# A change to a kernel

A Trainium2 kernel in Tile. Each change is traced through the code before it is run; then its result is given, and at the end why.

## The inputs

From the reference program:

~~~python
D_MODEL = 1024
BATCH = 1
SEQ = 256
DEPTH = 2
N_A = DEPTH // 2
N_B = DEPTH - N_A
CONV_W = 3
N_HEADS = 8
HEAD_DIM = D_MODEL // N_HEADS
BLOCK = 256
TOPK = 3
Q_CHUNK = 32
ROT_DIM = HEAD_DIM // 4
ROPE_THETA = 500000.0
MEM_LEN = 256
MEM_HEADS = 4
MEM_HEAD_DIM = D_MODEL // MEM_HEADS
D_FF = ((8 * D_MODEL + 3 * 256 - 1) // (3 * 256)) * 256
EPS = 1e-6
kernel_name = "yoco_shortconv_moba_hybrid"
_drawn_inputs = setup_inputs
def setup_inputs(seed: int = 0) -> dict:
    key = jax.random.key(seed)
    ks = jax.random.split(key, 24)
    f32 = jnp.float32
    def w(k, shape, fan_in):
        return jax.random.normal(k, shape, f32) * (fan_in ** -0.5)
    def gain(k, shape):
        return 1.0 + 0.02 * jax.random.normal(k, shape, f32)
    x = jax.random.normal(ks[0], (BATCH, SEQ, D_MODEL), f32)
    mem = jax.random.normal(ks[1], (BATCH, MEM_LEN, D_MODEL), f32)
    offset = jax.random.randint(ks[2], (BATCH, 1), 0, 8192, dtype=jnp.int32)
    positions = offset + jnp.arange(SEQ, dtype=jnp.int32)[None, :]
    return {
        "x": x,
        "mem": mem,
        "positions": positions,
        "norm_mix": gain(ks[3], (DEPTH, D_MODEL)),
        "norm_mem": gain(ks[4], (DEPTH, D_MODEL)),
        "norm_memkv": gain(ks[5], (DEPTH, D_MODEL)),
        "norm_ffn": gain(ks[6], (DEPTH, D_MODEL)),
        "norm_final": gain(ks[7], (D_MODEL,)),
        "conv_w_in": w(ks[8], (N_A, D_MODEL, 3 * D_MODEL), D_MODEL),
        "conv_w": w(ks[9], (N_A, CONV_W, D_MODEL), CONV_W),
        "conv_w_out": w(ks[10], (N_A, D_MODEL, D_MODEL), D_MODEL),
        "kv_norm": gain(ks[11], (D_MODEL,)),
        "w_kv": w(ks[12], (D_MODEL, 2 * D_MODEL), D_MODEL),
        "moba_w_q": w(ks[13], (N_B, D_MODEL, D_MODEL), D_MODEL),
        "moba_w_o": w(ks[14], (N_B, D_MODEL, D_MODEL), D_MODEL),
        "mem_w_q": w(ks[15], (DEPTH, D_MODEL, D_MODEL), D_MODEL),
        "mem_w_kv": w(ks[16], (DEPTH, D_MODEL, 2 * D_MODEL), D_MODEL),
        "mem_w_o": w(ks[17], (DEPTH, D_MODEL, D_MODEL), D_MODEL),
        "ffn_w_gu": w(ks[18], (DEPTH, D_MODEL, 2 * D_FF), D_MODEL),
        "ffn_w_down": w(ks[19], (DEPTH, D_FF, D_MODEL), D_FF),
    }
def setup_inputs(seed=0):
    import zlib
    import numpy as np
    out = dict(_drawn_inputs(seed))
    spreads = {}
    factors = {'norm_mem': 8.0, 'norm_memkv': 8.0, 'norm_ffn': 3.506, 'norm_final': 2.867, 'kv_norm': 8.0}
    for name, (base, spread) in spreads.items():
        noise = np.random.default_rng([zlib.crc32(name.encode()), seed]).standard_normal(out[name].shape)
        drawn = base * np.exp(spread * noise) if base else spread * noise
        out[name] = __import__('jax').numpy.asarray(drawn.astype(out[name].dtype))
    for name, factor in factors.items():
        out[name] = (out[name] * factor).astype(out[name].dtype)
    return out
~~~

## The kernel

This version passes the check below. Parts that the changes do not touch are left out, as marked.

~~~python
import math
from contextlib import ExitStack
import numpy as np
import concourse.bass as bass
import concourse.tile as tile
from concourse import mybir
from concourse._compat import with_exitstack
from concourse.masks import make_identity
F32 = mybir.dt.float32
F32R = mybir.dt.float32r
BF16 = mybir.dt.bfloat16
I32 = mybir.dt.int32
AF = mybir.ActivationFunctionType
OP = mybir.AluOpType
AX = mybir.AxisListType
P = 128
D = 1024
KD = D // P
T = 256
NH = 8
MH = 4
ROT = 32
HR = ROT // 2
DFF = 2816
NP = DFF // 256
EPS = 1e-6
MASKED = -1e30
LAG = 3
ROW_PAIRS = 2
RAWS = 5
WBUFS = 10
HALVES = 8
PAIRS = 4
SLACK = 100
COLD = 4700
HOLD = 300
AMPLE = 2
BANKWISE = 5
class Clock:
    COST = {"act": (50, 0.875), "dve": (67, 1.04), "pool": (460, 0.0)}
    def __init__(self):
        self.free = dict(pe=1300.0, act=0.0, dve=0.0, pool=0.0, dma=0.0)
        self.writes = {}
        self.last = 0.0
        self.table = None
    @property
    def now(self):
        return self.free["pe"]
    @staticmethod
    def span(ap):
        if ap.space == bass.MemoryType.PSUM:
            return ap.tensor.name, 0, 0
        return ap.tensor.name, ap.offset, ap.offset + sum(st * (n - 1) for st, n in ap.ap[1:])
    def ready(self, ap):
        name, a, b = self.span(ap)
        return max((t for c, d, t in self.writes.get(name, ()) if c <= b and a <= d), default=0.0)
    def note(self, engine, ns, outs, ins, latency=140):
        if engine == "pe" and self.now < COLD:
            ns *= 2
        start = max([self.free[engine]] + [self.ready(i) for i in ins])
        self.free[engine] = start + ns
        self.last = start + ns + latency
        for o in outs:
            name, a, b = self.span(o)
            kept = [w for w in self.writes.get(name, ()) if not (a <= w[0] and w[1] <= b)]
            self.writes[name] = kept + [(a, b, self.last)]
class Timed:
    def __init__(self, clock, name, engine):
        self.clock, self.name, self.engine = clock, name, engine
    def __getattr__(self, op):
        call = getattr(self.engine, op)
        def issue(out, *args, **kw):
            extra = [kw[k] for k in ("accum_out",) if kw.get(k) is not None]
            ins = [a for a in list(args) + list(kw.values()) if isinstance(a, bass.AP)]
            fixed, each = self.clock.COST[self.name]
            aps = sum(math.prod(a.shape[1:]) == 1 for a in ins)
            wide = max([math.prod(a.shape[1:]) for a in [out] + ins])
            for func in args:
                if func in (AF.Exp, AF.Silu, AF.Sin) and func != self.clock.table:
                    self.clock.table = func
                    fixed += 1280
            self.clock.note(self.name, fixed + each * wide + 80 * aps, [out] + extra,
                            [a for a in ins if not any(a is e for e in extra)])
            return call(out, *args, **kw)
        return issue
class Side:
    def __init__(self, clock, **free):
        self.clock = clock
        self.open = []
        self.free = {kind: [0.0] * n for kind, n in free.items()}
        self.feed = None
    def start(self, gen):
        item = [0.0, gen, False, False, False]
        self.open.append(item)
        self.step(item, self.clock.last)
        return item
    def step(self, item, last=0.0):
# ... lines 98 to 100 left out
        try:
            self.clock.last = last
            pause = next(item[1])
            item[0] = self.clock.last if pause is None else self.clock.now + pause
            item[4] = pause == 0
        except StopIteration:
            item[2] = True
            self.open.remove(item)
        item[3] = False
    def poll(self):
        for item in sorted(self.open, key=lambda i: i[0]):
            if not item[2] and item[0] <= self.clock.now:
                self.step(item)
        soon = any(self.clock.now <= i[0] <= self.clock.now + HOLD for i in self.open)
        self.feed.pump(soon)
    def others(self, item=None):
        for other in list(self.open):
            if other is not item and not other[2]:
                self.step(other)
    def finish(self, item):
        while not item[2]:
            self.step(item)
            if not item[2] and item[4]:
                self.others(item)
    def hold(self, kind):
        free = self.free[kind]
        while not free or min(free) > self.clock.now:
            yield 0 if not free else min(free) - self.clock.now
        free.remove(min(free))
    def grab(self, kind):
        free = self.free[kind]
        while not free:
            self.others()
        free.remove(min(free))
    def give(self, kind):
        self.free[kind].append(self.clock.last)
class Feed:
    def __init__(self, clock, items, load, high, low):
        self.clock, self.items, self.load, self.high, self.low = clock, items, load, high, low
        self.loaded = self.highs = self.lows = self.taken = self.freed = 0
        self.raw, self.ready = {}, {}
        self.hooks = {}
        self.limit = 5
    def load_to(self, n):
        while self.loaded < min(n, self.limit, len(self.items)):
            for hook in self.hooks.pop(self.loaded, ()):
                hook()
            self.raw[self.loaded] = self.load(self.items[self.loaded])
            self.loaded += 1
    def next_high(self):
        n = self.highs
        assert n - self.freed < WBUFS
        self.clock.free["act"] = max(self.clock.free["act"], self.clock.now)
        self.load_to(n + 1)
        self.ready[n] = self.high(self.items[n], self.raw[n])
        self.highs += 1
    def next_low(self):
        n = self.lows
        self.low(self.items[n], self.raw.pop(n), *self.ready[n])
        self.lows += 1
        self.load_to(self.lows + RAWS)
    def pump(self, soon):
        if soon and sum(it["halves"] for it in self.items[self.taken:self.lows]) >= AMPLE:
            return
        now, free = self.clock.now, self.clock.free
        n = self.lows
        if n < self.highs and free["dve"] <= now + SLACK and self.clock.ready(self.ready[n][0]) <= now + SLACK:
            self.next_low()
        n = self.highs
        if n < self.loaded and n - self.freed < WBUFS and free["act"] <= now + SLACK:
            if self.clock.ready(self.raw[n]) <= now + SLACK:
                self.next_high()
    def split_next(self):
        self.next_high()
        self.next_low()
    def take(self, name):
        n = self.taken
        assert self.items[n]["name"] == name, (name, self.items[n]["name"])
        self.taken += 1
        while self.highs <= n:
            self.next_high()
        while self.lows <= n:
            self.next_low()
        return self.ready.pop(n)
    def free(self, n=1):
        self.freed += n
class Act:
    def __init__(self, side, units):
        self.side, self.units, self.jobs = side, units, {}
    def parts(self, k, c=slice(None)):
        return [self.units[k // 4][:, k % 4, r, c] for r in range(2)]
    def need(self, k, halves=(0, 1)):
        for h in halves:
            for key in ((h, k // 4), (h, ("head", k // 2))):
                for job in self.jobs.pop(key, ()):
                    self.side.finish(job)
    def add_job(self, h, g, job):
        self.jobs.setdefault((h, g), []).append(job)
@with_exitstack
def yoco_kernel(
# ... lines 201 to 205 left out
):
    nc = tc.nc
    inv_freq = [float(np.float32(500000.0 ** (-2.0 * i / ROT))) for i in range(HR)]
    const = ctx.enter_context(tc.tile_pool(name="const", bufs=1))
    raws = ctx.enter_context(tc.tile_pool(name="raws", bufs=RAWS))
    wts = ctx.enter_context(tc.tile_pool(name="wts", bufs=WBUFS))
    acts = ctx.enter_context(tc.tile_pool(name="acts", bufs=8))
    halves = ctx.enter_context(tc.tile_pool(name="halves", bufs=HALVES))
    gains = ctx.enter_context(tc.tile_pool(name="gains", bufs=1))
    small = ctx.enter_context(tc.tile_pool(name="small", bufs=4))
    pairs = ctx.enter_context(tc.tile_pool(name="pairs", bufs=PAIRS))
    feat = ctx.enter_context(tc.tile_pool(name="feat", bufs=2))
    ps_acc = ctx.enter_context(tc.tile_pool(name="ps_acc", bufs=4, space=bass.MemoryType.PSUM))
    ps_gu = ctx.enter_context(tc.tile_pool(name="ps_gu", bufs=2, space=bass.MemoryType.PSUM))
    ps_tp = ctx.enter_context(tc.tile_pool(name="ps_tp", bufs=2, space=bass.MemoryType.PSUM))
    ctx.enter_context(tc.manual_schedule())
    clock = Clock()
    vector, scalar, pool = (Timed(clock, n, e) for n, e in
                            (("dve", nc.vector), ("act", nc.scalar), ("pool", nc.gpsimd)))
    side = Side(clock, tp=2, gu=2, half=HALVES, pair=PAIRS)
    def acc_tile(name):
        return ps_acc.tile([P, 512], F32, tag="acc", name=name)
    def gu_tile(name):
        return ps_gu.tile([P, 2, T], F32, tag="gu", name=name)
    def tp_tile(name):
        return ps_tp.tile([P, 4, P], F32, tag="tp", name=name)
    def half_tile(name, shape=(P, 512)):
        side.grab("half")
        return held_half(name, shape)
    def held_half(name, shape=(P, 512)):
        return halves.tile(list(shape), F32, tag="half", name=name)
    def new_act(name):
        return Act(side, [acts.tile([P, 4, 2, T], F32R, tag="unit", name=f"{name}_{g}") for g in range(2)])
    def unit_f32(name, shape):
        return acts.tile(shape, F32, tag="unit", name=name)
    def tok(h):
        return slice(h * P, (h + 1) * P)
    def bank(b):
        return slice(b * 512, (b + 1) * 512)
    def mm(o, l, r, start, stop, ns):
        nc.tensor.matmul(o, l, r, start=start, stop=stop)
        clock.note("pe", ns, [o], [l, r], 200)
    def transpose(o, i):
        nc.tensor.transpose(o, i, ident[:i.shape[0], :i.shape[0]])
        clock.note("pe", 109, [o], [i], 200)
    def mm3(o, a, b, start, stop):
        ns = 0.4167 * math.prod(b[0].shape[1:]) + 2
        mm(o, a[0], b[1], start, False, ns)
        side.poll()
        mm(o, a[1], b[0], False, False, ns)
        side.poll()
        mm(o, a[0], b[0], False, stop, ns)
    def load(dst, src):
        nc.sync.dma_start(dst, src)
        clock.free["dma"] = max(clock.free["dma"], clock.now + 1100)
        clock.note("dma", 1.43 * math.prod(dst.shape[1:]), [dst], [], 900)
    def row_plan(name, w, c0, gain=None, pieces=1, halves=1):
        return [dict(name=f"{name}_{k}", src=w[k * P:(k + 1) * P, c0:c0 + D], a=1, b=D,
                     gain=None if gain is None else (gain, k), pieces=pieces if k < 2 else 1,
                     halves=halves) for k in range(KD)]
    def col_plan(name, w, c0):
        return [dict(name=f"{name}_{g}", src=w[g * 512:(g + 1) * 512, c0:c0 + T], a=4, b=T, gain=None, pieces=1,
                     halves=2) for g in range(2)]
    def load_chunk(it):
        raw = raws.tile([P, it["a"], it["b"]], F32, tag="raw", name=f"raw_{it['name']}")
        src = it["src"].rearrange("(a p) n -> p a n", p=P)
        n = it["b"] // it["pieces"]
        for i in range(it["pieces"]):
            load(raw[:, :, i * n:(i + 1) * n], src[:, :, i * n:(i + 1) * n])
        return raw
    def split(hi, lo, src):
        scalar.copy(hi, src)
        vector.tensor_sub(lo, src, hi)
    def chunk_pieces(it):
        n = it["b"] // it["pieces"]
        return [slice(i * n, (i + 1) * n) for i in range(it["pieces"])]
    def split_high(it, raw):
        hi = wts.tile([P, it["a"], it["b"]], F32R, tag="hi", name=f"hi_{it['name']}")
        lo = wts.tile([P, it["a"], it["b"]], F32R, tag="lo", name=f"lo_{it['name']}")
        for c in chunk_pieces(it):
            if it["gain"] is None:
                scalar.copy(hi[:, :, c], raw[:, :, c])
            else:
                scalar.activation(hi[:, :, c], raw[:, :, c], AF.Copy, scale=gain_col(*it["gain"]))
        return hi, lo
    def split_low(it, raw, hi, lo):
        for c in chunk_pieces(it):
            if it["gain"] is None:
                vector.tensor_sub(lo[:, :, c], raw[:, :, c], hi[:, :, c])
            else:
                vector.scalar_tensor_tensor(lo[:, :, c], raw[:, :, c], gain_col(*it["gain"]), hi[:, :, c],
                                            op0=OP.mult, op1=OP.subtract)
    def ffn_steps():
        steps, n = [], 0
        for jp in range(NP):
            steps.append(("gu", jp))
            while jp >= ROW_PAIRS and n < min(jp - 2, NP - LAG):
                steps.append(("down", n))
                n += 1
        return steps, list(range(n, NP))
    def ffn_plan(l):
        steps, last = ffn_steps()
        plan = []
        for kind, jp in steps + [("down", jp) for jp in last]:
            if kind == "gu":
                plan += col_plan(f"wg{l}_{jp}", ffn_w_gu[l], jp * T)
                plan += col_plan(f"wu{l}_{jp}", ffn_w_gu[l], DFF + jp * T)
            else:
                for k in (2 * jp, 2 * jp + 1):
                    plan.append(dict(name=f"wd{l}_{k}", src=ffn_w_down[l][k * P:(k + 1) * P, :], a=1, b=D,
                                     gain=None, pieces=1, halves=2))
        return plan
    def q_plan(l):
        return [it for jp in range(4) for it in col_plan(f"mq{l}_{jp}", mem_w_q[l], jp * T)]
    plan = row_plan("memk0", mem_w_kv[0], 0, "memkv0", pieces=2, halves=2)
    for jp in range(4):
        for i, name in ((1, "wc"), (2, "wu"), (0, "wb")):
            plan += col_plan(f"{name}_{jp}", conv_w_in[0], i * D + jp * T)
    plan += row_plan("cout", conv_w_out[0], 0) + row_plan("memv0", mem_w_kv[0], D, "memkv0")
    plan += q_plan(0) + row_plan("mo0", mem_w_o[0], 0) + ffn_plan(0)
    plan += row_plan("k1", w_kv, 0, "kv") + row_plan("q1", moba_w_q[0], 0, "mix1") + row_plan("v1", w_kv, D, "kv")
    plan += row_plan("memk1", mem_w_kv[1], 0, "memkv1", halves=2) + row_plan("o1", moba_w_o[0], 0)
    plan += row_plan("memv1", mem_w_kv[1], D, "memkv1")
    plan += q_plan(1) + row_plan("mo1", mem_w_o[1], 0) + ffn_plan(1)
    feed = side.feed = Feed(clock, plan, load_chunk, split_high, split_low)
    def mm_rows(acc, act, k, h, w, b, start, stop):
        act.need(k, (h,))
        mm3(acc, act.parts(k, tok(h)), [r[:, 0, bank(b)] for r in w], start, stop)
        side.poll()
    def mm_cols(acc, act, w, j):
        for k in range(KD):
            act.need(k)
            x_both = act.units[k // 4][:, k % 4].rearrange("p r t -> p (r t)")
            hi, lo = (r[:, k % 4, j * P:(j + 1) * P] for r in w[k // 4])
            mm(acc.rearrange("p r t -> p (r t)"), hi, x_both, k == 0, False, 0.4167 * 2 * T + 2)
            side.poll()
            mm(acc[:, 0, :], lo, act.parts(k)[0], False, k == KD - 1, 0.4167 * T + 2)
            side.poll()
    def col_sum(acc, t):
        scalar.copy(t, acc[:, 1, :])
        yield
        vector.tensor_add(t, t, acc[:, 0, :])
        yield
    STRAIGHT = [(0, k, b) for k in range(KD) for b in range(2)] + \
        [(1, k, b) for k in range(BANKWISE) for b in range(2)] + \
        [(1, k, b) for b in range(2) for k in range(BANKWISE, KD)]
    LATE = [(0, k, b) for k in range(6) for b in range(2)] + [(1, k, b) for k in range(2) for b in range(2)] + \
        [(0, k, b) for k in (6, 7) for b in range(2)] + \
        [(1, k, b) for k in range(2, BANKWISE) for b in range(2)] + \
        [(1, k, b) for b in range(2) for k in range(BANKWISE, KD)]
    def proj_rows(act, name, done, order=STRAIGHT):
        chunks, accs = {}, {}
        for h, k, b in order:
            if (h, b) not in accs:
                accs[h, b] = acc_tile(f"acc_{name}_{h}_{b}")
            if k not in chunks:
                chunks[k] = feed.take(f"{name}_{k}")
            if h == 1 and b == 1:
                feed.free()
            mm_rows(accs[h, b], act, k, h, chunks[k], b, k == 0, k == KD - 1)
            if k == KD - 1:
                done(h, b, accs[h, b])
    def turn_parts(src, dst, h, g, gain=None):
        yield from side.hold("tp")
        pt = tp_tile("pt_h")
        for i in range(4):
            transpose(pt[:, i, :], src[:, i * P:(i + 1) * P])
        yield
        if gain is not None:
            yield from side.hold("half")
            t = held_half("xg", (P, 4, P))
            g0 = gain_col(gain, 4 * g)
            g4 = bass.AP(tensor=g0.tensor, offset=g0.offset, ap=[g0.ap[0], [1, 4], [0, P]])
            vector.tensor_mul(t, pt, g4)
            side.give("tp")
            yield
            pt = t
        yield from split_steps(dst.units[g][:, :, 0, tok(h)], dst.units[g][:, :, 1, tok(h)], pt,
                               "tp" if gain is None else "half")
    def split_steps(hi, lo, pt, kind="tp"):
        scalar.copy(hi, pt)
        yield
        vector.tensor_sub(lo, pt, hi)
        side.give(kind)
        yield
    def square_half(src, ss, b):
        junk = small.tile([P, 512], BF16, tag="junk", name="junk", bufs=2)
        scalar.activation(junk[:, :src.shape[1]], src, AF.Square, accum_out=ss[:, b:b + 1])
    def rstd_from(ss, rs):
        part = small.tile([P, 1], F32, tag="msp", name="msp")
        vector.tensor_scalar(part, ss[:, 0:1], 1.0 / D, EPS, op0=OP.mult, op1=OP.add)
        ms = small.tile([P, 1], F32, tag="ms", name="ms")
        vector.tensor_scalar(ms, ss[:, 1:2], 1.0 / D, part, op0=OP.mult, op1=OP.add)
        pool.tensor_tensor(rs, ms, neg_half, op=OP.pow)
    def load_gain(vec, name):
        g = gains.tile([P, D], F32, tag="gain", name=name)
        load(g, bass.AP(tensor=vec.tensor, offset=vec.offset, ap=[[0, P], [1, D]]))
        return g
    def keep(dst, acc, scale, b):
        if b == 0:
            scalar.activation(dst, acc, AF.Copy, scale=scale)
        else:
            vector.tensor_scalar(dst, acc, scale, None, op0=OP.mult)
    ident = const.tile([P, P], F32, name="ident")
    make_identity(nc, ident)
    neg_half = const.tile([P, 1], F32, name="neg_half")
    nc.gpsimd.memset(neg_half, -0.5)
    ones = const.tile([P, P], F32, name="ones")
    nc.gpsimd.memset(ones, 1.0)
    m_rs = const.tile([P, 2], F32, name="m_rs")
    m_rsb = const.tile([P, T], F32, name="m_rsb")
    g_cols = const.tile([P, 2, 7 * KD], F32, name="g_cols")
    GAINS = {"memkv0": (0, 0), "memkv1": (0, 1), "mem0": (1, 0), "mem1": (1, 1), "kv": (1, 2), "mix1": (1, 3)}
    def gain_col(name, k):
        t, i = GAINS[name]
        return g_cols[:, t, i * KD + k:i * KD + k + 1]
    def load_mem(h):
        ms = []
        for b in range(2):
            m = half_tile(f"m_{h}_{b}")
            load(m, mem[0, tok(h), bank(b)])
            ms.append(m)
        return ms
    def load_rows(n, vecs, name):
        r = half_tile(name)
        at = 0
        for v in vecs:
            v = v.rearrange("a (j p) -> (a j) p", p=P) if len(v.shape) == 2 else v.rearrange("(j p) -> j p", p=P)
            load(r[at:at + v.shape[0], :P], v)
            at += v.shape[0]
        return r[:at, :P]
    m0, m1 = [None, None], [None, None]
    def load_start(b):
        for h, m in enumerate((m0, m1)):
            m[b] = half_tile(f"m_{h}_{b}")
            load(m[b], mem[0, tok(h), bank(b)])
    load_start(0)
    g_rows0 = load_rows(16, [norm_memkv], "g_rows0")
    mT0 = new_act("mT0")
    feed.load_to(2)
    load_start(1)
    feed.load_to(RAWS)
    warm = acc_tile("warm")
    def warm_up(n):
        for _ in range(n):
            transpose(warm[:, :P], ident)
    warm_up(10)
    def cols_from_rows(t, rows):
        pt = tp_tile("pt_g")
        transpose(pt[:, 0, :rows.shape[0]], rows)
        vector.tensor_copy(g_cols[:, t, :rows.shape[0]], pt[:, 0, :rows.shape[0]])
    def start_transpose(i):
        h, g = divmod(i, 2)
        pt = tp_tile("pt_m")
        for j in range(4):
            transpose(pt[:, j, :], (m0, m1)[h][g][:, j * P:(j + 1) * P])
        return pt
    def start_split(i, pt):
        h, g = divmod(i, 2)
        u = mT0.units[g]
        split(u[:, :, 0, tok(h)], u[:, :, 1, tok(h)], pt)
    pt0 = start_transpose(0)
    cols_ps = acc_tile("cols_ps")
    transpose(cols_ps[:, :16], g_rows0)
    side.give("half")
    vector.tensor_copy(g_cols[:, 0, :16], cols_ps[:, :16])
    start_split(0, pt0)
    start_split(2, start_transpose(2))
    feed.split_next()
    warm_up(6)
    def turn_rest():
        for i in (1, 3):
            while clock.ready(m0[1] if i == 1 else m1[1]) > clock.now:
                yield 100
            yield from turn_parts((m0, m1)[i // 2][1], mT0, i // 2, 1)
# ... lines 481 to 483 left out
    def mem_rstd(ms, h):
        ss = small.tile([P, 2], F32, tag="ss", name="ss")
        for b in range(2):
            square_half(ms[b], ss, b)
        yield
        rstd_from(ss, m_rs[:, h:h + 1])
    def start_rstd():
# ... lines 491 to 495 left out
        for _ in range(4):
            side.give("half")
        yield 3000
        yield from side.hold("tp")
        pb = tp_tile("pb_rs")
        for h in range(2):
            diag = small.tile([P, P], F32, tag="diag", name="diag", bufs=1)
            vector.tensor_scalar(diag, ident, m_rs[:, h:h + 1], None, op0=OP.mult)
            yield
            mm(pb[:, h, :], ones, diag, True, True, 218)
            yield
        vector.tensor_copy(m_rsb, pb[:, :2, :].rearrange("p a b -> p (a b)"))
        side.give("tp")
    rstd_job = side.start(start_rstd())
    def mem_keys(name, mT, wait, ready=None):
        kT = Act(side, [])
        accs = [acc_tile(f"acc_{name}_{b}") for b in range(4)]
        def bank_done(b):
            yield wait[b]
            yield from side.hold("half")
            k_sb = held_half("k_sb", (P, 2, T))
            vector.tensor_mul(k_sb, accs[b].rearrange("p (a t) -> p a t", a=2),
                                 m_rsb[:, None, :].to_broadcast([P, 2, T]))
            yield
            u, j0 = kT.units[b // 2], 2 * (b % 2)
            scalar.copy(u[:, j0:j0 + 2, 0, :], k_sb)
            yield
            vector.tensor_sub(u[:, j0:j0 + 2, 1, :], k_sb, u[:, j0:j0 + 2, 0, :])
            side.give("half")
        def step(k, w, j, passes=((0, 0), (0, 1), (1, 0))):
            acc = accs[j // 2][:, (j % 2) * T:(j % 2 + 1) * T]
            mT.need(k)
            x = mT.parts(k)
            for a, b in passes:
                mm(acc, w[a][:, 0, j * P:(j + 1) * P], x[b], k == a == b == 0 and j % 2 == 0,
                   k == KD - 1 and a == 1 and j % 2 == 1, 0.4167 * T + 2)
                side.poll()
        for k in range(KD - 2):
            w = feed.take(f"{name}_{k}")
            if k == 0:
                for j0 in (0, 4):
                    for one in ((0, 0), (0, 1), (1, 0)):
                        for j in range(j0, j0 + 4):
                            step(k, w, j, (one,))
                feed.free()
                continue
            for j in range(KD):
                if j == KD - 1:
                    feed.free()
                step(k, w, j)
        ws = [feed.take(f"{name}_{k}") for k in (KD - 2, KD - 1)]
        for b in range(4):
            for i in range(2):
                for j in (2 * b, 2 * b + 1):
                    step(KD - 2 + i, ws[i], j)
            if ready is not None:
                side.finish(ready)
            if b % 2 == 0:
                kT.units.append(acts.tile([P, 4, 2, T], F32R, tag="unit", name=f"{name}_u{b // 2}"))
            kT.add_job(b % 2, b // 2, side.start(bank_done(b)))
        feed.free(2)
        return kT
    def mem_values(name, mT):
        vs = [acts.tile([P, 2, D], F32R, tag="unit", name=f"{name}_{h}") for h in range(2)]
        def keep_parts(h, b, acc):
            hi, lo = (vs[h][:, r, bank(b)] for r in range(2))
            scalar.activation(hi, acc, AF.Copy, scale=m_rs[:, h:h + 1])
            yield
            vector.scalar_tensor_tensor(lo, acc, m_rs[:, h:h + 1], hi, op0=OP.mult, op1=OP.subtract)
        jobs = []
        proj_rows(mT, name, lambda h, b, acc: jobs.append(side.start(keep_parts(h, b, acc))))
        return vs, jobs
    x_sb = const.tile([P, 2, D], F32, name="x_sb")
    stats, rstd = {}, {}
    def squares(h, b):
        if b == 0:
            stats[h] = small.tile([P, 2], F32, tag="ss", name="ss")
        square_half(x_sb[:, h, bank(b)], stats[h], b)
        if b == 1:
            yield
            rstd[h] = small.tile([P, 1], F32, tag="rs", name="rs")
            rstd_from(stats[h], rstd[h])
            yield
    class Plain:
        def __init__(self, name, gain=None):
            self.act = None
            self.name, self.gain = name, gain
        def fill(self, h, b):
            if self.act is None:
                self.act = new_act(self.name)
            def run():
                yield
                yield from turn_parts(x_sb[:, h, bank(b)], self.act, h, b, self.gain)
                yield from squares(h, b)
            self.act.add_job(h, b, side.start(run()))
    class Normed:
        def __init__(self, name, vec):
            self.act = None
            self.name, self.vec = name, vec
        def load_gain(self):
            self.gain = load_gain(self.vec, f"g_{self.name}")
        def fill(self, h, b):
            if self.act is None:
                self.act = new_act(self.name)
            if b == 0:
                self.first = side.start(self.square_first(h))
            else:
                job = side.start(self.run(h, self.first))
                for g in range(2):
                    self.act.add_job(h, g, job)
        def square_first(self, h):
            yield
            yield from squares(h, 0)
        def run(self, h, first):
            yield
            side.finish(first)
            yield from squares(h, 1)
            hns = []
            for g in range(2):
                yield from side.hold("half")
                hn = held_half("hn")
                vector.scalar_tensor_tensor(hn, x_sb[:, h, bank(g)], rstd[h], self.gain[:, bank(g)],
                                               op0=OP.mult, op1=OP.mult)
                hns.append(hn)
            yield
            for g in range(2):
                yield from turn_parts(hns[g], self.act, h, g)
                side.give("half")
    def residual(into):
        def done(h, b, acc):
            xs = x_sb[:, h, bank(b)]
            vector.tensor_add(xs, xs, acc)
            into.fill(h, b)
        return done
    in_mix = Normed("mix0", norm_mix[0])
    cs = const.tile([P, 2, 2, ROT], F32, name="cs")
    causal = const.tile([P, P], F32, name="causal")
    cw = const.tile([P, 3 * KD], F32, name="cw")
    def tables():
# ... lines 635 to 637 left out
        g_rows1 = load_rows(32, [norm_mem, kv_norm, norm_mix[1]], "g_rows1")
        cw_rows = load_rows(3 * KD, [conv_w[0]], "cw_rows")
        while max(clock.ready(g_rows1), clock.ready(cw_rows)) > clock.now:
            yield 500
        yield from side.hold("tp")
        pt = tp_tile("pt_c")
        transpose(pt[:, 0, :32], g_rows1)
        transpose(pt[:, 1, :3 * KD], cw_rows)
        side.give("half")
        side.give("half")
        yield
        vector.tensor_copy(g_cols[:, 1, :32], pt[:, 0, :32])
        vector.tensor_copy(cw, pt[:, 1, :3 * KD])
        side.give("tp")
        yield
    def angles():
        freq = const.tile([P, HR], F32, name="freq")
        for i in range(HR):
            nc.gpsimd.memset(freq[:, i:i + 1], inv_freq[i])
        pos_i = const.tile([P, 2], I32, name="pos_i")
# ... lines 658 to 660 left out
        pos_f = const.tile([P, 2], F32, name="pos_f")
        vector.tensor_copy(pos_f, pos_i)
        ang = const.tile([P, 2, HR], F32, name="ang")
        for h in range(2):
            vector.tensor_scalar(ang[:, h, :], freq, pos_f[:, h:h + 1], None, op0=OP.mult)
        turns = const.tile([P, 2, HR], F32, name="turns")
        magic = 1.5 * 2.0 ** 23
        vector.tensor_scalar(turns, ang, 1.0 / (2.0 * math.pi), magic, op0=OP.mult, op1=OP.add)
        yield
        vector.tensor_scalar(turns, turns, magic, None, op0=OP.subtract)
        rest = 2.0 * math.pi
        for bits in (5, 16, 24, 60):
            part = math.floor(rest * 2.0 ** bits) / 2.0 ** bits
            rest -= part
            vector.scalar_tensor_tensor(ang, turns, -part, ang, op0=OP.mult, op1=OP.add)
            yield
        lim = 3.1415925
        vector.tensor_scalar(ang, ang, lim, -lim, op0=OP.min, op1=OP.max)
        yield
        cosang = const.tile([P, 2, HR], F32, name="cosang")
        vector.scalar_tensor_tensor(cosang, ang, -1.0, ang, op0=OP.mult, op1=OP.max)
        vector.tensor_scalar(cosang, cosang, -1.0, math.pi / 2, op0=OP.mult, op1=OP.add)
        yield
        for i in range(2):
# ... lines 685 to 687 left out
    def start_x():
        in_mix.load_gain()
        for h in range(2):
            for b in range(2):
                load(x_sb[:, h, bank(b)], x[0, tok(h), bank(b)])
        def norm_x():
            while clock.ready(x_sb[:, 0, bank(0)]) > clock.now:
                yield 200
            for h in range(2):
                for b in range(2):
                    in_mix.fill(h, b)
                    yield 500
        x_job.append(side.start(norm_x()))
    x_job = []
    feed.hooks[5] = [start_x]
    feed.hooks[14] = [lambda: x_job.append(side.start(tables()))]
    feed.limit = len(plan)
    feed.load_to(feed.lows + RAWS)
    memk0 = mem_keys("memk0", mT0, (1, 3000, 6000, 9000), rstd_job)
    def short_conv(act, into):
        yT = new_act("yT")
        def gate_sum(acc, c):
            yield from col_sum(acc, c)
            side.give("gu")
        def conv(j, acc, pieces, jobs):
            z, u = pieces
            yield from col_sum(acc, u)
            side.give("gu")
            side.finish(jobs[0])
            vector.tensor_mul(z, z, u)
            side.finish(x_job[1])
            yield
            y = u
            scalar.activation(y, z, AF.Copy, scale=cw[:, 2 * KD + j:2 * KD + j + 1])
            yield
            for i in (1, 2):
                tap = cw[:, (2 - i) * KD + j:(2 - i) * KD + j + 1]
                vector.scalar_tensor_tensor(y[:, i:], z[:, :T - i], tap, y[:, i:], op0=OP.mult, op1=OP.add)
            yield
        def out_gate(j, acc, pieces, jobs):
            b = feat.tile([P, T], F32, tag="f2", name="b_sb")
            yield from col_sum(acc, b)
            side.finish(jobs[1])
            y = pieces[1]
            vector.tensor_mul(y, y, b)
            yield
            u = yT.units[j // 4]
            scalar.copy(u[:, j % 4, 0, :], y)
            yield
            vector.tensor_sub(u[:, j % 4, 1, :], y, u[:, j % 4, 0, :])
            yield
        for jp in range(4):
            wc, wu, wb = ([feed.take(f"{name}_{jp}_{g}") for g in range(2)] for name in ("wc", "wu", "wb"))
            for jj in range(2):
                j = 2 * jp + jj
                pieces = [feat.tile([P, T], F32, tag=f"f{i}", name=f"conv{i}") for i in range(2)]
                jobs = []
                for i, w in enumerate((wc, wu)):
                    side.grab("gu")
                    cu = gu_tile("cu")
                    mm_cols(cu, act, w, jj)
                    if jj:
                        feed.free(2)
                    jobs.append(side.start(gate_sum(cu, pieces[i]) if i == 0 else conv(j, cu, pieces, jobs)))
                pb = acc_tile("pb").rearrange("p (r t) -> p r t", r=2)
                mm_cols(pb, act, wb, jj)
                if jj:
                    feed.free(2)
                job = side.start(out_gate(j, pb, pieces, jobs))
                for h in range(2):
                    yT.add_job(h, j // 4, job)
        proj_rows(yT, "cout", residual(into))
    def softmax(s, p, scale, minus):
        mx = small.tile([P, 2], F32, tag="mx", name="mx")
        vector.tensor_reduce(mx, s, axis=AX.X, op=OP.max)
        nb = small.tile([P, 2], F32, tag="nb", name="nb")
        if isinstance(minus, float):
            vector.tensor_scalar(nb, mx, minus, None, op0=OP.mult)
        else:
            vector.tensor_mul(nb, mx, minus)
        yield
        sums = small.tile([P, 2], F32, tag="sums", name="sums")
        for i in range(2):
            scalar.activation(p[:, i, :], s[:, i, :], AF.Exp, bias=nb[:, i:i + 1],
                              scale=scale if isinstance(scale, float) else scale[:, i:i + 1],
                              accum_out=sums[:, i:i + 1])
        side.give("gu")
        yield
        ri = small.tile([P, 2], F32, tag="ri", name="ri")
# ... lines 777 to 780 left out
    def mem_attention(l, kT, values, src, into):
        act = src.act
        vs, v_jobs = values
        oT = new_act(f"oT_mem{l}")
        sc = small.tile([P, 2, 2], F32, tag="sc", name="sc", bufs=1)
        def scales():
            for h in range(2):
                for i, f in enumerate((1.0 / 16.0, -1.0 / 16.0)):
                    vector.tensor_scalar(sc[:, i, h:h + 1], rstd[h], f, None, op0=OP.mult)
            yield
        def q_part(acc, q, dt):
            t = feat.tile([P, T], F32, tag=f"f{dt}", name="q_sb")
            yield from col_sum(acc, t)
            scalar.copy(q[:, dt, 0, :], t)
            yield
            vector.tensor_sub(q[:, dt, 1, :], t, q[:, dt, 0, :])
            yield
        def attend(n, q, q_jobs):
# ... lines 799 to 804 left out
            for dt in range(2):
                kT.need(2 * n + dt)
            for h in range(2):
                for dt in range(2):
                    mm3(s[:, h, :], [q[:, dt, r, tok(h)] for r in range(2)], kT.parts(2 * n + dt), dt == 0, dt == 1)
            side.give("pair")
            yield
            yield from side.hold("half")
            p = held_half("p", (P, 2, T))
            yield from softmax(s, p, sc[:, 0, :], sc[:, 1, :])
            yield from side.hold("tp")
            pt = tp_tile("pt_p")
            for mt in range(2):
                for h in range(2):
                    transpose(pt[:, 2 * mt + h, :], p[:, h, mt * P:(mt + 1) * P])
            side.give("half")
            yield from side.hold("pair")
            pT = pairs.tile([P, 2, 2, T], F32R, tag="pair", name="pT")
# ... lines 823 to 828 left out
            for dt in range(2):
                c = slice((2 * n + dt) * P, (2 * n + dt + 1) * P)
                for mt in range(2):
                    mm3(po[:, dt, :], [vs[mt][:, r, c] for r in range(2)], [pT[:, mt, r, :] for r in range(2)],
                        mt == 0, mt == 1)
            side.give("pair")
            yield
            u, j0 = oT.units[n // 2], 2 * (n % 2)
            yield from split_steps(u[:, j0:j0 + 2, 0, :], u[:, j0:j0 + 2, 1, :], po)
        into.load_gain()
        for jp in range(4):
            w = [feed.take(f"mq{l}_{jp}_{g}") for g in range(2)]
            side.grab("pair")
            q = pairs.tile([P, 2, 2, T], F32R, tag="pair", name="q")
            q_jobs = []
            for dt in range(2):
                acc = acc_tile("q_acc").rearrange("p (r t) -> p r t", r=2)
                mm_cols(acc, act, w, dt)
                if jp == dt == 0:
                    side.start(scales())
                q_jobs.append(side.start(q_part(acc, q, dt)))
            feed.free(2)
            job = side.start(attend(jp, q, q_jobs))
            for h in range(2):
                oT.add_job(h, ("head", jp), job)
        proj_rows(oT, f"mo{l}", residual(into), LATE)
    def swiglu(l, src, done, fine_end=False, at_end=None):
        act = src.act
        guT = Act(side, [])
        def unit_of(j):
            if j // 4 == len(guT.units):
                guT.units.append(acts.tile([P, 4, 2, T], F32R, tag="unit", name=f"guT{l}_{j // 4}"))
            return guT.units[j // 4], j % 4
        def gu_w(jp):
            return [[feed.take(f"{name}{l}_{jp}_{g}") for g in range(2)] for name in ("wg", "wu")]
        def silu(src):
            sg = feat.tile([P, T], F32, tag="f0", name="sg")
            scalar.activation(sg, src, AF.Silu)
            return sg
        def times(sg, up):
            gg = feat.tile([P, T], F32, tag="f1", name="gg")
            vector.tensor_mul(gg, up, sg)
            return gg
        def gate_up_rows(jp, w, h):
            side.grab("gu")
            gu = gu_tile("gu")
            for part in range(2):
                for k in range(KD):
                    act.need(k, (h,))
                    mm3(gu[:, part, :], act.parts(k, tok(h)), [r[:, k % 4, :] for r in w[part][k // 4]],
                        k == 0, k == KD - 1)
                    side.poll()
            u, j0 = unit_of(2 * jp)
            def turn():
                sg = silu(gu[:, 0, :])
                yield
                gg = times(sg, gu[:, 1, :])
                side.give("gu")
                yield
                yield from side.hold("tp")
                pt = tp_tile("pt_g")
                for i in range(2):
                    transpose(pt[:, i, :], gg[:, i * P:(i + 1) * P])
                yield
                yield from split_steps(u[:, j0:j0 + 2, 0, tok(h)], u[:, j0:j0 + 2, 1, tok(h)], pt[:, :2, :])
            guT.add_job(h, jp // 2, side.start(turn()))
        def gate_up(jp):
            w = gu_w(jp)
            for jj in range(2):
                u, j = unit_of(2 * jp + jj)
                pieces = [feat.tile([P, T], F32, tag=f"f{i}", name=f"gu_sb{i}") for i in range(2)]
                gate = None
                for part in range(2):
# ... lines 902 to 904 left out
                    if jj:
                        feed.free(2)
                    if part == 0:
                        gate = side.start(gate_steps(gu, pieces[0]))
                    else:
                        job = side.start(up_steps(gu, pieces, gate, u[:, j, 0, :], u[:, j, 1, :]))
                for h in range(2):
                    guT.add_job(h, (2 * jp + jj) // 4, job)
        def gate_steps(gu, g):
            yield from col_sum(gu, g)
            side.give("gu")
            scalar.activation(g, g, AF.Silu)
            yield
        def up_steps(gu, pieces, gate, hi, lo):
            yield from col_sum(gu, pieces[1])
            side.give("gu")
            side.finish(gate)
            g, up = pieces
            vector.tensor_mul(up, up, g)
            yield
            scalar.copy(hi, up)
            yield
            vector.tensor_sub(lo, up, hi)
            yield
        def down_w(jp):
            return [feed.take(f"wd{l}_{2 * jp + i}") for i in range(2)]
        def down(jp, w, h, b, acc=None, c=(0, 512), first=0, end=NP - 1):
            for i in range(2):
                k = 2 * jp + i
                guT.need(k, (h,))
                mm3(accs[h][b][:, c[0]:c[1]] if acc is None else acc, guT.parts(k, tok(h)),
                    [r[:, 0, b * 512 + c[0]:b * 512 + c[1]] for r in w[i]],
                    k == 2 * first, k == 2 * end + 1)
                side.poll()
# ... lines 939 to 944 left out
        accs = [[acc_tile(f"ff{l}_{h}_{b}") for b in range(2)] for h in range(2)]
# ... lines 946 to 979 left out
    def moba(src, into):
# ... lines 981 to 986 left out
        def turned(dst, key):
            def turn(h, b, acc, r):
# ... lines 989 to 991 left out
                t = small.tile([P, 2, 4, ROT], F32, tag="rope", name="rope", bufs=1)
# ... lines 993 to 1008 left out
                side.give("tp")
            def done(h, b, acc):
                turning[key, h, b] = side.start(turn(h, b, acc, half_tile("r")))
            return done
# ... lines 1013 to 1057 left out
        def mem_bank(g):
            mT1.units.append(acts.tile([P, 4, 2, T], F32R, tag="unit", name=f"mT1_{g}"))
            def turn_mem(h):
                yield 2000 * h
                yield from turn_parts(m_rows[h][g], mT1, h, g)
                side.give("half")
            for h in range(2):
                mT1.add_job(h, g, side.start(turn_mem(h)))
        mem_bank(0)
        oT = new_act("oT_moba")
        def attend_all():
            yield 1500
            for h in range(2):
                for hp in range(4):
                    attending[h, hp] = side.start(attend(h, hp, oT))
                    yield 4000
        every = side.start(attend_all())
        v_jobs = {}
        def keep_v(h, b, acc):
            keep(v_sb[:, h, bank(b)], acc, rstd[h], b)
            v_jobs[h, b] = True
# ... lines 1079 to 1087 left out
    def finish(h, b, acc, c=(0, 512)):
# ... lines 1089 to 1093 left out
        junk = small.tile([P, 512], BF16, tag="junk", name="junk", bufs=2)
        sq = small.tile([P, 1], F32, tag="sq", name="sq")
        scalar.activation(junk[:, :xs.shape[1]], xs, AF.Square, accum_out=sq)
        ms = small.tile([P, 1], F32, tag="ms", name="ms")
# ... lines 1098 to 1102 left out
        if end:
            rs = small.tile([P, 1], F32, tag="rs", name="rs")
# ... lines 1105 to 1123 left out
_INS = ["x", "mem", "positions", "norm_mix", "norm_mem", "norm_memkv", "norm_ffn", "norm_final",
        "conv_w_in", "conv_w", "conv_w_out", "kv_norm", "w_kv", "moba_w_q", "moba_w_o",
        "mem_w_q", "mem_w_kv", "mem_w_o", "ffn_w_gu", "ffn_w_down"]
def kernel(**inputs):
# ... lines 1128 to 1131 left out
    for name in _INS:
        a = np.ascontiguousarray(inputs[name])
        arrays[f"in_{name}_dram"] = a
        args.append(nc.dram_tensor(f"in_{name}_dram", a.shape, mybir.dt.from_np(a.dtype), kind="ExternalInput").ap())
    args.append(nc.dram_tensor("out_dram", (1, T, D), F32, kind="ExternalOutput").ap())
# ... lines 1137 to 1141 left out
~~~

## The check

Each version is built for the chip and then run in the instruction-level simulator with its race detector on. The run must end, and the outputs must be finite and agree with the reference within bounds. A version can fail by a data race, a semaphore race, a deadlock, NaN or inf, wrong values, a read of memory that it has not written, or a refusal by the build. The simulator fills memory that was never written with NaN and refuses most reads of bytes that still belong to an earlier tile. Tile gives a tile its slot at its first write; tiles of one tag take their slots in the order in which the code first writes them, while other ready work may be reordered; a deadlock over slots is found when the kernel is built.

## Change 1, to the kernel above

~~~diff
--- before.py
+++ after.py
@@ -332,6 +332,32 @@
         act.need(k, (h,))
         mm3(acc, act.parts(k, tok(h)), [r[:, 0, bank(b)] for r in w], start, stop)
         side.poll()
+    def proj_split(act, name, done):
+        chunks = []
+        for h, b in ((0, 0), (0, 1), (1, 0), (1, 1)):
+            accs = [acc_tile(f"acc_{name}_{h}_{b}_{r}") for r in range(2)]
+            for k in range(KD):
+                if len(chunks) == k:
+                    chunks.append(feed.take(f"{name}_{k}"))
+                act.need(k, (h,))
+                if h == b == 1:
+                    feed.free()
+                a = act.parts(k, tok(h))
+                for n, (i, j) in enumerate(((0, 1), (1, 0), (0, 0))):
+                    for r in range(2):
+                        rows = slice(64 * r, 64 * r + 64)
+                        mm(accs[r], a[i][rows], chunks[k][j][rows, 0, bank(b)], k == n == 0, k == KD - 1 and n == 2,
+                           0.4167 * 256 + 2)
+                    side.poll()
+            t = half_tile("split_sum")
+            def add(h, b, accs, t):
+                scalar.copy(t, accs[1])
+                yield
+                vector.tensor_add(t, t, accs[0])
+                yield
+                yield from done(h, b, t)
+                side.give("half")
+            yield side.start(add(h, b, accs, t))
     def mm_cols(acc, act, w, j):
         for k in range(KD):
             act.need(k)
@@ -562,9 +588,7 @@
             scalar.activation(hi, acc, AF.Copy, scale=m_rs[:, h:h + 1])
             yield
             vector.scalar_tensor_tensor(lo, acc, m_rs[:, h:h + 1], hi, op0=OP.mult, op1=OP.subtract)
-        jobs = []
-        proj_rows(mT, name, lambda h, b, acc: jobs.append(side.start(keep_parts(h, b, acc))))
-        return vs, jobs
+        return vs, list(proj_split(mT, name, keep_parts))
     x_sb = const.tile([P, 2, D], F32, name="x_sb")
     stats, rstd = {}, {}
     def squares(h, b):
~~~

### Trace

1. The hunks.
- Hunk 1 adds the generator `proj_split`. Per (h, b) it takes two `acc` tiles of `ps_acc`, issues 64-row matmuls on `rows` 0:64 and 64:128, takes a `half` slot `t`, and starts a side job `add`. It also touches `feed.take` and `feed.free` (tags `hi`, `lo`).
- Hunk 2 replaces the `proj_rows` call in `mem_values` by `list(proj_split(mT, name, keep_parts))`. `keep_parts` now reads SBUF `t` in place of a PSUM tile.

2. Shapes. `a[i][rows]` is `units[k // 4][:, k % 4, r, tok(h)]` cut to [64, 128]. `chunks[k][j][rows, 0, bank(b)]` is [64, 512]. The output is [128, 512] fp32, 2048 bytes a partition, one bank. Both operands start at partition 0 for r = 0 and at 64 for r = 1, which fits the Trainium skill's "TensorE: Matmul & The Clock Gate": the tile's row comes from the operands' start partition, one of 0/32/64/96. Contraction row 128k + 64r + p meets the same row on both sides. The passing code uses float32r only at 128 rows; the Trainium skill does not say whether float32r with a 64-row tile is refused. That stays open.

3. Flags and terms. The pairs (i, j) = (0,1), (1,0), (0,0) equal the three terms of `mm3`. `k == n == 0` chains to k == n and n == 0, so it is true only at k = 0, n = 0, once for r = 0 and once for r = 1. At k = 1, n = 1, n == 0 fails. At k = 7, n = 2 both stop. Each tile gets 24 matmuls, one start, the whole bank written by that start. `accs[0] + accs[1]` covers all 1024 rows.

4. Do two row tiles write one bank? The Trainium skill's "PSUM — Partial Sum Buffer" warns that different row tiles may not write one bank together. Within a group, `accs[0]` takes only rows 0:64 and `accs[1]` only rows 64:128, and both are live, so the banks differ. Across groups: tag `acc` has 4 slots and eight tiles are first written in the order (0,0,r0), (0,0,r1), (0,1,r0), and so on. Group 3 reuses banks of earlier tiles, possibly with the other row tile. A slot is released only after all accessors of its tile, and those include the ScalarE or VectorE read in `add`, which itself follows the last matmul. The new write is thereby ordered behind a cross-engine read, not by queue order alone. The `side.poll()` between pairs may insert full-array matmuls or transposes, and these write `tp`, `gu` or other live tiles.

5. Can the `acc` slots deadlock? Group 1 holds 2, group 2 holds 2 more, group 3 needs group 1's. Under `manual_schedule` the matter is whether the reader is issued where it can run. `side.start(add(...))` steps at once, so `scalar.copy(t, accs[1])` is issued before group 2. The item's time becomes `clock.last`, about 50 + 448 + 140 ns after the last matmul is ready. Group 2 has 48 matmuls of 108.7 ns, about 5.2 µs, with 24 polls, so `vector.tensor_add(t, t, accs[0])` is issued in group 2, before group 3 first writes. The same holds for group 2 against group 4. Any lag of ScalarE behind the PE clock would need to exceed roughly 4 µs to break this; `pump` issues a high copy only with `free["act"] <= now + SLACK`.

6. Leftover `acc` tiles on entry. By the plan, `memv0` follows `cout` and `memv1` follows `o1`. For `cout`, `residual` issues `vector.tensor_add(xs, xs, acc)` directly in `done`, so all four readers precede the first new matmul. The call for `o1` lies in left-out lines of `moba`. On exit, group 4's `accs[0]` is read a few polls into `mem_attention`; group 3's two slots serve the first two `q_acc` tiles, and `mm_cols` polls 16 times each.

7. The `half` slots. `half_tile` calls `side.grab("half")`, which loops `others()` until the count is non-zero. `t` is first written by `scalar.copy` in the first step, so grab order equals write order. `side.give("half")` runs after `yield from done(h, b, t)`: `keep_parts` has one yield, and on resumption the `scalar_tensor_tensor` is issued and the give follows in that step. Four grabs, four gives a call, provided each job ends. At most two `t` are live of 8. The grab comes after group n's matmuls while holders such as `Plain.run` with a gain advance through `others()`, needing only `tp` and `half`. Holders inside `moba` are left out.

8. Do the jobs end before `vs` is read? Each `yield side.start(...)` returns the item, and `list` gathers four, the same type and order (0,0), (0,1), (1,0), (1,1) as before. The jobs now have four steps in place of two. The use of `v_jobs` falls in left-out lines of `attend`; `finish` loops `while not item[2]`, which is independent of the step count. The first `attend` reaches `vs` only after 32 `mm_cols` polls and a softmax. `add` receives `h, b, accs, t` as arguments, so no late binding occurs.

9. Engines and operands. `scalar.copy(t, accs[1])` reads PSUM and writes all [128, 512] of `t`. `tensor_add` has one PSUM input, within the limit of one, and its bank differs from the one ScalarE read. `scalar.activation(hi, t, ...)` writes float32r from SBUF fp32, and the `scalar_tensor_tensor` has `t`, `m_rs[:, h:h + 1]` and `hi` all starting at partition 0, which meets the equal-start rule in the Trainium skill's "VectorE: DVE Perf Modes". The chain ScalarE write, VectorE update, ScalarE read, VectorE read runs on one tile whose accesses Tile tracks.

10. Weight slots. Eight chunks are taken in group 1 (`len(chunks) == k` holds for k = 0..7) and stay to group 4: 8 of `WBUFS` = 10, as the old order did through h = 0. `feed.free()` runs 8 times, at h = b = 1, keeping `freed` level. Does it come too early? The free for chunk k precedes its six matmuls, and a poll lies after each pair. A new `hi` tile issued there on ScalarE may wait for a slot until the PE finishes chunk k. Those matmuls wait on `accs` slots, whose readers (group 2's copy and add) were issued during or before group 3, ahead on both queues. The matching `lo` write needs `ready(hi)`, and likewise waits only on PE work that depends on nothing later. In `next_high`, when `take` calls it, `assert n - self.freed < WBUFS` sees at most n − freed = 7 once earlier chunks are freed.

11. Removed waits. `mm_rows` did `act.need` and `side.poll`; both reappear. No pool grows: `t` is 2 KiB like every `half`.

12. Weighing. No certain fault was found. Possible ones, in order met: a build refusal of 64-row float32r matmuls, then a slot deadlock from shifted timing in unseen `moba` code. The riskiest new access is concurrent row-tile writes to PSUM, closed by `accs = [acc_tile(...) for r in range(2)]` giving each row tile its own bank. The version is expected to pass.

Verdict before the run: it passes the check (chance of passing: 70 in 100).

### Result

The version passed the check. It also gave the right result on a Trainium2 chip.

## Why change 1 passed

A near version failed with a data race:

~~~text
PsumBankConflict: PSUM bank conflict (core 0): PE WRITE(acc_cout_0_1_1317) and the earlier PE WRITE(acc_cout_0_1_1317) both use PSUM bank 1, partitions 0-31, and nothing orders them: the earlier instruction is PE instruction #631 and engine PE is only synchronized with PE instructions through #565. PSUM collision: two Tensor Engine matmuls from different row tiles (stationary operands at SBUF partitions 64 and 0, tiling mode 64x128) write the same PSUM bank quadrant (partitions 0-127 and 0-127) without ordering. The PE array runs different row tiles of one tiling mode concurrently; on trn2 this is NRT error 1004 (PSUM_COLLISION) at 4 or more fp32 columns per matmul and silently wrong sums at [cut]
~~~

From that version to this one (the hunks that bear on the fault; one other is left out):

~~~diff
--- before.py
+++ after.py
@@ -333,15 +333,30 @@
         mm3(acc, act.parts(k, tok(h)), [r[:, 0, bank(b)] for r in w], start, stop)
         side.poll()
-    def mm_rows_pair(accs, act, k, h, w, start, stop):
-        act.need(k, (h,))
-        a = act.parts(k, tok(h))
-        ns = 0.4167 * 512 / 2 + 2
-        for n, (i, j) in enumerate(((0, 1), (1, 0), (0, 0))):
-            for turn in range(2):
-                for half in range(2):
-                    r = slice(64 * half, 64 * half + 64)
-                    b = (half + turn) % 2
-                    mm(accs[b], a[i][r], w[j][r, 0, bank(b)], start and n == turn == 0, stop and n == 2 and turn == 1, ns)
-            side.poll()
+    def proj_split(act, name, done):
+        chunks = []
+        for h, b in ((0, 0), (0, 1), (1, 0), (1, 1)):
+            accs = [acc_tile(f"acc_{name}_{h}_{b}_{r}") for r in range(2)]
+            for k in range(KD):
+                if len(chunks) == k:
+                    chunks.append(feed.take(f"{name}_{k}"))
+                act.need(k, (h,))
+                if h == b == 1:
+                    feed.free()
+                a = act.parts(k, tok(h))
+                for n, (i, j) in enumerate(((0, 1), (1, 0), (0, 0))):
+                    for r in range(2):
+                        rows = slice(64 * r, 64 * r + 64)
+                        mm(accs[r], a[i][rows], chunks[k][j][rows, 0, bank(b)], k == n == 0, k == KD - 1 and n == 2,
+                           0.4167 * 256 + 2)
+                    side.poll()
+            t = half_tile("split_sum")
+            def add(h, b, accs, t):
+                scalar.copy(t, accs[1])
+                yield
+                vector.tensor_add(t, t, accs[0])
+                yield
+                yield from done(h, b, t)
+                side.give("half")
+            yield side.start(add(h, b, accs, t))
     def mm_cols(acc, act, w, j):
         for k in range(KD):
@@ -367,16 +382,4 @@
     def proj_rows(act, name, done, order=STRAIGHT):
         chunks, accs = {}, {}
-        if order is STRAIGHT:
-            for h in range(2):
-                accs = [acc_tile(f"acc_{name}_{h}_{b}") for b in range(2)]
-                for k in range(KD):
-                    if h == 0:
-                        chunks[k] = feed.take(f"{name}_{k}")
-                    else:
-                        feed.free()
-                    mm_rows_pair(accs, act, k, h, chunks[k], k == 0, k == KD - 1)
-                for b in range(2):
-                    done(h, b, accs[b])
-            return
         for h, k, b in order:
             if (h, b) not in accs:
~~~

The riskiest new access is the pair of 64-row matmuls on `rows` 0:64 and 64:128. The rule cited in step 4 applies: different row tiles may not write one PSUM bank at the same time, and software must keep them apart. The near version's message states the same rule.

`accs = [acc_tile(f"acc_{name}_{h}_{b}_{r}") for r in range(2)]` with `mm(accs[r], a[i][rows], ...)` ties each tile to one row tile for all its 24 matmuls. The two partial sums meet only after evacuation, in `scalar.copy(t, accs[1])` and `vector.tensor_add(t, t, accs[0])`. A reused slot is released after those reads, which follow the tile's last matmul.

The near version picked the tile by `b = (half + turn) % 2`. `accs[1]` then takes rows 64:128 (turn 0, half 1) and, as the very next matmul, rows 0:64 (turn 1, half 0), with only queue order between them. Its `if order is STRAIGHT` branch sent `cout` there. The message names `acc_cout_0_1_1317` twice, bank 1, stationary operands at partitions 64 and 0; PE instruction #631 is likely the turn 0, half 1 write. The message predicts error 1004 on trn2 for that version (no chip run of it is shown). This version drops that branch, so `cout` goes through `mm_rows` as in the original kernel; `mm_rows` uses all 128 rows, so no second row tile exists there. Only `mem_values` now uses row tiles.

The trace in hindsight. Step 4 decided it: each row tile has its own live `acc` tile, and a reused bank is ordered behind the read in `add`. The counts hold: 24 matmuls a tile, 48 a group at 108.7 ns, about 5.2 µs, four steps a job, 8 frees. The result settles step 2's open doubt: 64-row float32r matmuls build and gave the right result on the chip. It also settles the slot deadlock feared in step 12. Steps 6 and 7 rested on left-out lines of `moba`, step 8 on left-out lines of `attend`, and step 5 on an estimate from the kernel's `Clock`.

To carry over. When a matmul is split into row tiles (operands starting at partitions 0 and 64), list which PSUM tile each row tile writes over the inner loops. Check that no PSUM bank quadrant takes writes from two row tiles of one tiling mode with only queue order between them.
